# A change to a kernel

A Trainium2 kernel in Tile for eight cores. Each change is traced through the code before it is run; then its result is given, and at the end why.

## The inputs

From the reference program:

~~~python
D_MODEL = 1024
BATCH = 1
SEQ = 256
DEPTH = 2
CHUNK = 64
PLE_DIM = 256
N_MIXERS = 2
N_LAYERS_A = (DEPTH + 1) // 2
N_LAYERS_B = DEPTH // 2
EPS = 1e-6
GMLP_BLOCK = 128
GMLP_DIM = 2 * D_MODEL
GMLP_GROUPS = 8
GMLP_GROUP_DIM = GMLP_DIM // GMLP_GROUPS
MLSTM_INNER = 2 * D_MODEL
MLSTM_HEADS = 8
MLSTM_HEAD_DIM = MLSTM_INNER // MLSTM_HEADS
MLSTM_CONV = 4
QKV_BLOCK = 4
QKV_NBLK = MLSTM_INNER // QKV_BLOCK
D_FF = 2816
N_EXPERTS = 8
TOP_K = 2
kernel_name = 'hybrid_gmlp_mlstm_moe_streaming'
~~~

The reference program's inputs, by name, type and shape, before any split over the cores:

~~~text
x: bfloat16 [1, 256, 1024]
p: bfloat16 [2, 1, 256, 256]
norm_mix: bfloat16 [2, 1024]
norm_ffn: bfloat16 [2, 1024]
norm_ple: bfloat16 [2, 1024]
norm_final: bfloat16 [1024]
ga_w_in: bfloat16 [1, 1024, 4096]
ga_ln_g: bfloat16 [1, 2048]
ga_ln_b: bfloat16 [1, 2048]
ga_w_s: bfloat16 [1, 8, 128, 128]
ga_b_s: bfloat16 [1, 8, 128]
ga_w_out: bfloat16 [1, 2048, 1024]
mb_w_in: bfloat16 [1, 1024, 4096]
mb_conv_w: bfloat16 [1, 4, 2048]
mb_conv_b: bfloat16 [1, 2048]
mb_wq: bfloat16 [1, 512, 4, 4]
mb_wk: bfloat16 [1, 512, 4, 4]
mb_wv: bfloat16 [1, 512, 4, 4]
mb_w_gate: bfloat16 [1, 6144, 16]
mb_b_gate: bfloat16 [1, 16]
mb_norm_g: bfloat16 [1, 2048]
mb_skip: bfloat16 [1, 2048]
mb_w_out: bfloat16 [1, 2048, 1024]
fd_w_gate: bfloat16 [1, 1024, 2816]
fd_w_up: bfloat16 [1, 1024, 2816]
fd_w_down: bfloat16 [1, 2816, 1024]
fe_router: bfloat16 [1, 1024, 8]
fe_w_gate: bfloat16 [1, 8, 1024, 2816]
fe_w_up: bfloat16 [1, 8, 1024, 2816]
fe_w_down: bfloat16 [1, 8, 2816, 1024]
ple_w_proj: bfloat16 [2, 256, 1024]
ple_w_gate: bfloat16 [2, 1024, 1024]
~~~

## The kernel

This version passes the check below. Parts that the changes do not touch are left out, as marked.

~~~python
import concourse.bass as bass
from concourse import mybir
C8 = ("core_a", "core_b", "hbm")
GROUPS = [list(range(8))]
BF = mybir.dt.bfloat16
F32 = mybir.dt.float32
I32 = mybir.dt.int32
ALU = mybir.AluOpType
ACT = mybir.ActivationFunctionType
AX = mybir.AxisListType
EPS = 1e-6
CAP = 128
PBYTES = 39 * 1024
REGIONS = {
    "a": "x_tok h_tok x_oc vg uT ctb vh gT gtmp0 gtmp1 gt1 lbf bsf onf rsw lbr bsr ws wT aT sg0 sg1 vst vsr p_tok t1_0 t1_1",
    "b": "zt sxT xcT qT kT va xmT gpart grecv fe zer Bc ar Mr mrow W PT hn oT o1 gs sgx",
    "c": "x6g th6 s6 hs y esg0 esg1 eat0 eat1 xgf htb hb hrt sel selw swT rtf x5t x6 yout iota lgr",
}
def input_shard_spec():
    return {
        "norm_ffn": (None, C8),
        "norm_ple": (None, C8),
        "norm_final": (C8,),
        "ga_ln_g": (None, C8),
        "ga_ln_b": (None, C8),
        "ga_w_s": (None, C8, None, None),
        "ga_b_s": (None, C8, None),
        "ga_w_out": (None, C8, None),
        "mb_conv_w": (None, None, C8),
        "mb_conv_b": (None, C8),
        "mb_wq": (None, C8, None, None),
        "mb_wk": (None, C8, None, None),
        "mb_wv": (None, C8, None, None),
# ... lines 34 to 42 left out
        "fe_w_down": (None, C8, None, None),
        "ple_w_proj": (None, None, C8),
        "ple_w_gate": (None, None, C8),
    }
def kernel(tc, ins, outs):
    nc = tc.nc
    V, A, P, T, S = nc.vector, nc.scalar, nc.gpsimd, nc.tensor, nc.sync
    out = outs[0]
    from contextlib import ExitStack
    with ExitStack() as st:
        st.enter_context(tc.manual_schedule(engines={mybir.EngineType.PE, mybir.EngineType.Activation, mybir.EngineType.DVE}))
        wp = st.enter_context(tc.sbuf_pool(name="wp", bufs=1))
        sb = st.enter_context(tc.sbuf_pool(name="sb", bufs=1))
        pp = st.enter_context(tc.psum_pool(name="pp", bufs=8))
        def ps(shape, dt=F32):
            return pp.tile(shape, dt, name="ps", tag="ps")
        slots, cursor = {}, {"p": 0, "a": 0, "b": 0, "c": 0}
        region = {n: r for r, names in REGIONS.items() for n in names.split()}
        def sbt(shape, dt, name, tag=None):
            size = 2 if dt == BF else 4
            for d in shape[1:]:
                size *= d
            size = (size + 31) // 32 * 32
            key = tag or name
            if key not in slots:
                r = region.get(key, "p")
                slots[key] = (cursor[r] + (0 if r == "p" else PBYTES), size)
                cursor[r] += size
                assert r != "p" or cursor[r] <= PBYTES, cursor
            off, cap = slots[key]
            assert size <= cap, name
            return sb.tile(shape, dt, name=name, offset=off)
        def wtile(shape, off, name):
            return wp.tile(shape, BF, name=name, offset=off)
        pend = []
        def load(o, i):
            d = S.dma_start(out=o, in_=i)
            for g in pend:
                tc.add_manual_dep(
                    d.ins, g.ins.name,
                    mybir.DependencyInfo(mybir.DependencyClass.Sync, mybir.DependencyReason.DATA), reason="pace")
            return d
        def gate(inst):
            pend.clear()
            pend.append(inst)
        x_tok = sbt([128, 2, 1024], BF, "x_tok")
        for b in range(2):
            S.dma_start(out=x_tok[:, b], in_=ins["x"][0, b * 128:(b + 1) * 128, :])
        prA = sbt([10, 128], BF, "prA")
        A.dma_start(out=prA[0:8], in_=ins["norm_mix"][0].rearrange("(c f) -> c f", f=128))
        A.dma_start(out=prA[8:10], in_=ins["ga_ln_g"].rearrange("l (c f) -> (l c) f", f=128))
        pid = S.partition_id()
        gin = wtile([128, 8, 2, 256], 0, "gin")
        gv = ins["ga_w_in"][0].rearrange("(c p) f -> p c f", p=128)
        for uv in (1, 0):
            S.dma_start(out=gin[:, :, uv, :], in_=gv[:, :, bass.ds(pid * 256 + uv * 2048, 256)])
        ws = sbt([128, 128], BF, "ws")
        S.dma_start(out=ws[:], in_=ins["ga_w_s"][0, 0])
        bsr = sbt([1, 128], BF, "bsr")
        S.dma_start(out=bsr[:], in_=ins["ga_b_s"][0])
        lbr = sbt([1, 256], BF, "lbr")
        S.dma_start(out=lbr[:], in_=ins["ga_ln_b"][:, :])
        gout = wtile([128, 2, 1024], 8192, "gout")
        S.dma_start(out=gout[:], in_=ins["ga_w_out"][0].rearrange("(c p) f -> p c f", p=128))
        x_oc = sbt([128, 2, 128], BF, "x_oc")
        S.dma_start(out=x_oc[:], in_=ins["x"][0, :, bass.ds(pid * 128, 128)].rearrange("(b p) f -> p b f", p=128))
        fdg = wtile([128, 8, 352], 12288, "fdg")
        fdu = wtile([128, 8, 352], 17920, "fdu")
        fdd = wtile([128, 3, 1024], 23552, "fdd")
        S.dma_start(out=fdg[:], in_=ins["fd_w_gate"][0].rearrange("(c p) f -> p c f", p=128))
# ... lines 113 to 115 left out
        V.memset(wsrc[:], 0.0)
        ones = sbt([128, 128], BF, "ones")
        V.memset(ones[:], 1.0)
        onesf = sbt([128, 128], F32, "onesf")
        V.memset(onesf[:], 1.0)
        ident = sbt([128, 128], BF, "ident")
        P.memset(ident[:], 0.0)
        P.affine_select(out=ident[:], in_=ident[:], pattern=[[-1, 128]], compare_op=ALU.not_equal,
                        fill=1.0, base=0, channel_multiplier=1)
        warm = sbt([128, 1], F32, "warm")
        def preload(func):
            A.activation(out=warm[:], in_=epst[:], func=func)
        def busy_pe(n):
            wps = ps([128, 512])
            for _ in range(n):
                T.matmul(wps[:], lhsT=ones[:], rhs=wsrc[:], start=True, stop=True)
        preload(ACT.Sqrt)
        busy_pe(9)
        identf = sbt([128, 128], F32, "identf")
        P.tensor_copy(identf[:], ident[:])
        prB = sbt([20, 128], BF, "prB")
        NF, NP, NM1, CW, CB, NG, SK = 0, 2, 4, 5, 13, 15, 17
        for o, n, src in (
            (NF, 2, ins["norm_ffn"][:, :]),
            (NP, 2, ins["norm_ple"][:, :]),
            (CW, 8, ins["mb_conv_w"][0].rearrange("j (c f) -> (j c) f", f=128)),
            (CB, 2, ins["mb_conv_b"].rearrange("l (c f) -> (l c) f", f=128)),
            (NG, 2, ins["mb_norm_g"].rearrange("l (c f) -> (l c) f", f=128)),
            (SK, 2, ins["mb_skip"].rearrange("l (c f) -> (l c) f", f=128)),
        ):
            P.dma_start(out=prB[o:o + n], in_=src)
        S.dma_start(out=prB[NM1:NM1 + 1], in_=ins["norm_mix"][1:2, bass.ds(pid * 128, 128)])
        gfr = sbt([1, 128], BF, "gfr")
        P.dma_start(out=gfr[:], in_=ins["norm_final"].rearrange("(o f) -> o f", o=1))
        wq4 = sbt([128, 3, 2, 4], BF, "wq4")
        for i, nm in enumerate(("mb_wq", "mb_wk", "mb_wv")):
            P.dma_start(out=wq4[:, i], in_=ins[nm][0].rearrange("(c n) i j -> (n i) c j", c=2))
        bgc = sbt([16, 1], BF, "bgc")
        P.dma_start(out=bgc[:], in_=ins["mb_b_gate"].rearrange("o g -> g o"))
        rtb = sbt([128, 8], BF, "rtb")
        P.dma_start(out=rtb[:], in_=ins["fe_router"][0])
        def load_fd():
            load(fdu[:], ins["fd_w_up"][0].rearrange("(c p) f -> p c f", p=128))
            load(fdd[:, 0:2, :], ins["fd_w_down"][0, 0:256, :].rearrange("(c p) f -> p c f", p=128))
            load(fdd[0:96, 2, :], ins["fd_w_down"][0, 256:352, :])
        pw = [wtile([128, 8, 128], 41984 + l * 2560, f"pw{l}") for l in range(2)]
        pj = [wtile([128, 2, 128], 41984 + l * 2560 + 2048, f"pj{l}") for l in range(2)]
        p_tok = sbt([128, 2, 2, 256], BF, "p_tok")
        def load_ple():
            load(p_tok[:], ins["p"].rearrange("l o (b t) f -> t (l o b) f", b=2).rearrange("t (l b) f -> t l b f", l=2))
            for l in range(2):
                load(pj[l][:], ins["ple_w_proj"][l].rearrange("(c p) f -> p c f", p=128))
                load(pw[l][:], ins["ple_w_gate"][l].rearrange("(c p) f -> p c f", p=128))
        wgt = sbt([128, 3, 2, 16], BF, "wgt")
        min_ = wtile([128, 8, 2, 256], 29696, "min_")
        mout = wtile([128, 2, 1024], 37888, "mout")
        def load_mlstm():
            wgv = ins["mb_w_gate"][0].rearrange("(k r) g -> k r g", k=3)
            for k in range(3):
                load(wgt[:, k], wgv[k, bass.ds(pid * 256, 256), :].rearrange("(c p) g -> p c g", p=128))
            mv = ins["mb_w_in"][0].rearrange("(c p) f -> p c f", p=128)
            for xz in range(2):
                load(min_[:, :, xz, :], mv[:, :, bass.ds(pid * 256 + xz * 2048, 256)])
            load(mout[:], ins["mb_w_out"][0].rearrange("(c p) f -> p c f", p=128))
        NCH, NA = 11, 7
        eg_v = ins["fe_w_gate"][0, 0].rearrange("(c p) f -> p c f", p=128)
        eu_v = ins["fe_w_up"][0, 0].rearrange("(c p) f -> p c f", p=128)
        ed_v = ins["fe_w_down"][0, 0].rearrange("(m p) f -> p m f", p=128)
        chunks = {}
        def load_piece(n):
            for _ in range(n):
                k = sum(len(c) for c in chunks.values())
                if k == 3 * NCH:
                    return
                j, i = divmod(k, 3)
                off = 47104 + j * 12288 if j < NA else (j - NA) * 12288 if j < NA + 3 else 47104 + (j - NA - 3) * 12288
                c = chunks.setdefault(j, [])
                if i < 2:
                    t = wtile([128, 8, 256], off + 4096 * i, f"e{i}_{j}")
                    load(t[:], (eg_v, eu_v)[i][:, :, j * 256:(j + 1) * 256])
                else:
                    t = wtile([128, 2, 1024], off + 8192, f"ed{j}")
                    load(t[:], ed_v[:, 2 * j:2 * j + 2, :])
                c.append(t)
        def rsqrt(o, i, scale=1.0, bias=None):
            A.activation(out=o, in_=i, func=ACT.Sqrt, scale=scale, bias=epst[:] if bias is None else bias)
            V.reciprocal(o, o)
        nt = sbt([128, 4], I32, "nt")
        na = sbt([128, 4], F32, "na")
        nb = sbt([128, 4], F32, "nb")
        def newton_rsqrt(y, v, n):
            t, a, b = nt[:, 0:n], na[:, 0:n], nb[:, 0:n]
            V.tensor_scalar(out=t, in0=v.bitcast(I32), scalar1=1, scalar2=None, op0=ALU.logical_shift_right)
            V.tensor_scalar(out=y.bitcast(I32), in0=t, scalar1=-1.0, scalar2=1597463007.0, op0=ALU.mult, op1=ALU.add)
            for _ in range(2):
                V.tensor_tensor(out=a, in0=y, in1=y, op=ALU.mult)
                V.scalar_tensor_tensor(out=b, in0=a, scalar=-0.5, in1=v, op0=ALU.mult, op1=ALU.mult)
                V.scalar_tensor_tensor(out=y, in0=b, scalar=1.5, in1=y, op0=ALU.add, op1=ALU.mult)
        HB = [slice(0, 128), slice(128, 256)]
        class Norm:
            def __init__(self, gcol, name, smul=1.0):
                self.gcol, self.smul = gcol, smul
                self.xg = sbt([128, 256], BF, "xg")
                self.sq = sbt([128, 256], BF, "sq")
                self.sp = sbt([128, 2], F32, "sp")
                self.x = sbt([128, 256], F32, name, tag="x" + str(int(name[1]) % 2))
                self.hr = sbt([128, 8, 256], BF, "hr", tag="hT")
                self.sr = sbt([128, 8, 2], F32, "sr")
                self.outs = [self.hr, self.sr]
                self.nsem = 3
            def half(self, cc, sems, b, xr):
                h = HB[b]
                V.tensor_scalar(out=self.xg[:, h], in0=xr[b][:], scalar1=self.gcol, scalar2=None, op0=ALU.mult)
                A.activation(out=self.sq[:, h], in_=xr[b][:], func=ACT.Square)
                cc.remote_dma_broadcast_einops(self.hr[:, :, h], self.xg[:, h], remote_sem=sems[b], repeat="R p t -> S p R t")
            def finish(self, cc, sems, xr, fill):
                s_ps = ps([128, 2])
                for b in range(2):
# ... lines 234 to 237 left out
                for b in range(2):
                    A.activation(out=self.x[:, HB[b]], in_=xr[b][:], func=ACT.Copy)
                busy_pe(5)
                if fill:
                    fill()
                cc.wait_inc(sems[0], 16, acquire=[self.hr[:, :, HB[0]]])
                w = cc.wait_inc(sems[1], 16, acquire=[self.hr[:, :, HB[1]]])
                cc.wait_inc(sems[2], 16, acquire=[self.sr[:]])
                return w
        def project(w, a, x, nxt, fill=None, fill2=None, busy=4, after=None):
            send = sbt([128, 8, 256], BF, "send")
            recv = sbt([128, 8, 256], BF, "recv")
            xr = [ps([128, 128]) for _ in range(2)]
            n = len(w)
            with tc.collective(replica_groups=GROUPS, shared_outs=[recv[:]] + [o[:] for o in nxt.outs], sems=2 + nxt.nsem) as cc:
                for b in range(2):
                    if a is not None:
                        ab = a(b)
                    for q in range(2):
                        po = ps([128, 4, 128])
                        for m in range(4):
                            for k in range(n):
                                T.matmul(po[:, m], lhsT=w[k][:, (4 * q + m) * 128:(4 * q + m + 1) * 128], rhs=ab[k],
                                         start=k == 0, stop=k == n - 1)
                        o = send[:, 4 * q:4 * q + 4, HB[b]]
                        if q:
                            A.activation(out=o, in_=po[:], func=ACT.Copy)
                        else:
                            V.tensor_copy(o, po[:])
                    cc.remote_dma_broadcast_einops(recv[:, :, HB[b]], send[:, :, HB[b]], remote_sem=cc.sems[b],
                                                   rearrange="R p S t -> S p R t")
                for b in range(2):
                    T.matmul(xr[b][:], lhsT=identf[:], rhs=x[:, HB[b]], start=True, stop=False)
                busy_pe(busy)
                if fill:
                    fill()
                cc.wait_inc(cc.sems[0], 16, acquire=[recv[:, :, HB[0]]])
                w1 = cc.wait_inc(cc.sems[1], 16, acquire=[recv[:, :, HB[1]]])
                if after:
                    gate(w1)
                    after()
                for b in range(2):
                    for r in range(8):
                        T.matmul(xr[b][:], lhsT=ident[:], rhs=recv[:, r, HB[b]], start=False, stop=r == 7)
                    nxt.half(cc, cc.sems[2:], b, xr)
                return nxt.finish(cc, cc.sems[2:], xr, fill2)
        def rstd_of(sr, act=None):
            v = sbt([128, 2], F32, "rv")
            V.tensor_reduce(out=v[:], in_=sr[:].rearrange("p r b -> p b r"), axis=AX.X, op=ALU.add)
            r = sbt([128, 2], F32, "rstd")
            if act is None:
                newton_rsqrt(r[:], v[:], 2)
            else:
                A.activation(out=r[:], in_=v[:], func=ACT.Sqrt)
                preload(act)
                V.reciprocal(r[:], r[:])
            return r
        def row_of(r):
            rb = sbt([128, 2, 128], F32, "rb")
            r_ps = ps([128, 256])
            for b in range(2):
                V.tensor_scalar(out=rb[:, b], in0=onesf[:], scalar1=r[:, b:b + 1], scalar2=None, op0=ALU.mult)
                T.matmul(r_ps[:, b * 128:(b + 1) * 128], lhsT=rb[:, b], rhs=identf[:], start=True, stop=True)
            row = sbt([128, 256], F32, "row")
            A.activation(out=row[:], in_=r_ps[:], func=ACT.Copy)
            return row
        pa_ps = ps([128, 10], BF)
        T.transpose(pa_ps[:], prA[:], ident[0:10, 0:10])
        pa = sbt([128, 10], F32, "pa")
        h_tok = sbt([128, 2, 1024], BF, "h_tok")
        ss = sbt([128, 2], F32, "ss")
        rs0 = sbt([128, 2], F32, "rs0")
        hT = sbt([128, 8, 256], BF, "hT")
        tps = [[ps([128, 4, 128], BF) for _ in range(2)] for _ in range(2)]
        A.activation(out=h_tok[:, 0], in_=x_tok[:, 0], func=ACT.Square, accum_out=ss[:, 0:1])
        V.scalar_tensor_tensor(out=h_tok[:, 1], in0=x_tok[:, 1], scalar=1.0, in1=x_tok[:, 1], op0=ALU.mult,
                               op1=ALU.mult, accum_out=ss[:, 1:2])
        for b in range(2):
            rsqrt(rs0[:, b:b + 1], ss[:, b:b + 1], 1.0 / 1024)
            V.tensor_scalar(out=h_tok[:, b], in0=x_tok[:, b], scalar1=rs0[:, b:b + 1], scalar2=None, op0=ALU.mult)
        V.tensor_copy(pa[:], pa_ps[:])
        for b in range(2):
            for c in range(8):
                T.transpose(tps[b][c // 4][:, c % 4], h_tok[:, b, c * 128:(c + 1) * 128], ident[:])
            for c in range(8):
                o = hT[:, c, b * 128:(b + 1) * 128]
                if c % 2 and b == 0:
                    A.activation(out=o, in_=tps[b][c // 4][:, c % 4], func=ACT.Copy, scale=pa[:, c:c + 1])
                else:
                    V.tensor_scalar(out=o, in0=tps[b][c // 4][:, c % 4], scalar1=pa[:, c:c + 1], scalar2=None, op0=ALU.mult)
        preload(ACT.Gelu)
        v_ps = [ps([128, 256]) for _ in range(2)]
        vg = sbt([128, 2, 256], F32, "vg")
        vst = sbt([128, 2, 6], F32, "vst")
        for b in range(2):
            for k in range(8):
                T.matmul(v_ps[b][:], lhsT=hT[:, k, b * 128:(b + 1) * 128], rhs=gin[:, k, 1, :], start=k == 0, stop=k == 7)
            A.activation(out=vg[:, b], in_=v_ps[b][:], func=ACT.Gelu)
            V.bn_stats(out=vst[:, b], in_=vg[:, b])
        vsr = sbt([128, 8, 2, 6], F32, "vsr")
        with tc.collective(replica_groups=GROUPS, shared_outs=[vsr[:]], sems=1) as cc:
            inc = cc.remote_dma_broadcast_einops(vsr[:], vst[:], remote_sem=cc.sems[0], repeat="R p b f -> S p R b f")
            w = cc.wait_inc(cc.sems[0], inc, acquire=[vsr[:]])
        gate(w)
        load_fd()
        load_ple()
        x0 = sbt([128, 256], F32, "x0")
        xo_ps = ps([128, 256], BF)
        for b in range(2):
            T.transpose(xo_ps[:, b * 128:(b + 1) * 128], x_oc[:, b], ident[:])
        V.tensor_copy(x0[:], xo_ps[:])
        wT = sbt([128, 128], BF, "wT")
        w_ps = ps([128, 128], BF)
        T.transpose(w_ps[:], ws[:], ident[:])
        V.tensor_copy(wT[:], w_ps[:])
        V.memset(wT[64:128, 0:64], 0.0)
        u_ps = [ps([128, 256]) for _ in range(2)]
        uT = sbt([128, 2, 256], F32, "uT")
        for ct in range(2):
            for k in range(8):
                T.matmul(u_ps[ct][:], lhsT=gin[:, k, 0, ct * 128:(ct + 1) * 128], rhs=hT[:, k, :], start=k == 0, stop=k == 7)
            A.activation(out=uT[:, ct], in_=u_ps[ct][:], func=ACT.Gelu)
        preload(ACT.Sqrt)
        blk = sbt([128, 32], BF, "blk")
        P.memset(blk[:], 1.0)
        P.affine_select(out=blk[:], in_=blk[:], pattern=[[-4, 32]], compare_op=ALU.is_ge, fill=0.0, base=0,
                        channel_multiplier=1)
        P.affine_select(out=blk[:], in_=blk[:], pattern=[[4, 32]], compare_op=ALU.is_ge, fill=0.0, base=3,
                        channel_multiplier=-1)
        cmask = sbt([128, 256], F32, "cmask")
        P.memset(cmask[:], 0.0)
        P.affine_select(out=cmask[:], in_=cmask[:], pattern=[[1, 256]], compare_op=ALU.is_ge, fill=-1e30, base=0,
                        channel_multiplier=-1)
        bd = sbt([128, 3, 2, 32, 4], BF, "bd")
        for i in range(3):
# ... lines 373 to 375 left out
        def bdm(i, ct):
            return bd[:, i, ct].rearrange("p n j -> p (n j)")
        pb = sbt([128, 20], F32, "pb")
        def col(i):
            return pb[:, i:i + 1]
        r_ps = ps([1, 128])
        T.matmul(r_ps[:], lhsT=ones[:, 0:1], rhs=wT[:], start=True, stop=True)
        rsw = sbt([1, 128], F32, "rsw")
        V.tensor_copy(rsw[:], r_ps[:])
        lbf = sbt([1, 256], F32, "lbf")
        P.tensor_copy(lbf[:], lbr[:])
        bsf = sbt([1, 128], F32, "bsf")
        P.tensor_copy(bsf[:], bsr[:])
        ct_ps = ps([128, 2, 128])
        for ct in range(2):
            T.matmul(ct_ps[:, ct], lhsT=lbf[:, ct * 128:(ct + 1) * 128], rhs=rsw[:], start=True, stop=False)
            T.matmul(ct_ps[:, ct], lhsT=onesf[0:1, :], rhs=bsf[:], start=False, stop=True)
        ctb = sbt([128, 2, 128], F32, "ctb")
        A.activation(out=ctb[:], in_=ct_ps[:], func=ACT.Copy)
        busy_pe(3)
        uL = sbt([128, 2, 256], F32, "gtmp0")
        uC = sbt([128, 2, 256], F32, "gtmp1")
        for ct in range(2):
            P.tensor_scalar(out=uL[:, ct], in0=uT[:, ct], scalar1=pa[:, 8 + ct:9 + ct], scalar2=None, op0=ALU.mult)
        for ct in range(2):
            P.tensor_tensor(out=uC[:, ct].rearrange("p (b t) -> p b t", b=2), in0=uT[:, ct].rearrange("p (b t) -> p b t", b=2),
                            in1=ctb[:, ct].unsqueeze(1).broadcast_to([128, 2, 128]), op=ALU.mult)
        vh = sbt([128, 2, 256], BF, "vh")
        mv2 = sbt([128, 2, 2], F32, "mv2")
        vrv = sbt([128, 2], F32, "vrv")
        vrs = sbt([128, 2], F32, "vrs")
        for b in range(2):
            V.bn_aggr(out=mv2[:, b], in_=vsr[:, :, b, :])
        V.tensor_scalar(out=vrv[:], in0=mv2[:, :, 1], scalar1=EPS, scalar2=None, op0=ALU.add)
        newton_rsqrt(vrs[:], vrv[:], 2)
        gT = sbt([128, 2, 256], BF, "gT")
        gt1 = sbt([128, 2, 2, 128], F32, "gt1")
        for b in range(2):
            V.tensor_scalar(out=vh[:, b], in0=vg[:, b], scalar1=mv2[:, b, 0:1], scalar2=vrs[:, b:b + 1],
                            op0=ALU.subtract, op1=ALU.mult)
        for b in range(2):
            mx = ps([128, 2, 128])
            for ct in range(2):
                T.matmul(mx[:, ct], lhsT=vh[:, b, ct * 128:(ct + 1) * 128], rhs=wT[:], start=True, stop=True)
            V.tensor_tensor(out=gt1[:, b], in0=mx[:], in1=uL[:, :, HB[b]], op=ALU.mult)
            V.tensor_tensor(out=gT[:, :, HB[b]], in0=gt1[:, b], in1=uC[:, :, HB[b]], op=ALU.add)
        bdT = sbt([128, 6, 128], BF, "bdT")
        Gw = sbt([128, 2, 2, 16], BF, "Gw")
        def fill0():
            pb_ps = ps([128, 20], BF)
            T.transpose(pb_ps[:, 0:19], prB[0:19], ident[0:19, 0:19])
            V.tensor_copy(pb[:, 0:19], pb_ps[:, 0:19])
            for i in range(3):
                t_ps = ps([128, 2, 128], BF)
                for ct in range(2):
                    T.transpose(t_ps[:, ct], bdm(i, ct), ident[:])
                V.tensor_copy(bdT[:, 2 * i:2 * i + 2], t_ps[:])
        bq = sbt([128, 2, 128], BF, "bq")
        dg = sbt([128, 4, 2, 128], BF, "dg")
        b8 = sbt([16, 1], F32, "b8")
        def fill1():
            V.tensor_scalar(out=bq[:], in0=bd[:, 0].rearrange("p c n j -> p c (n j)"), scalar1=1.0 / 16, scalar2=None, op0=ALU.mult)
            for j in range(4):
                for ct in range(2):
                    V.tensor_scalar(out=dg[:, j, ct], in0=ident[:], scalar1=col(CW + 2 * j + ct), scalar2=None, op0=ALU.mult)
            V.tensor_scalar(out=b8[:], in0=bgc[:], scalar1=0.125, scalar2=None, op0=ALU.mult)
        n1 = Norm(col(NF), "x1")
        w = project([gout[:, 0], gout[:, 1]], lambda b: [gT[:, ct, HB[b]] for ct in range(2)], x0, n1, fill0, fill1)
        gate(w)
        load_mlstm()
        load_piece(3)
        hr, sr, x1 = n1.hr, n1.sr, n1.x
        FT = [(0, 128), (128, 128), (256, 96)]
        aT = sbt([128, 3, 256], BF, "aT")
        gps = []
        for m, (f0, fn) in enumerate(FT):
            g_ps = ps([128, 2, 256])
            gps.append(g_ps)
            for i, wt in enumerate((fdg, fdu)):
                for k in range(8):
                    T.matmul(g_ps[0:fn, i], lhsT=wt[:, k, f0:f0 + fn], rhs=hr[:, k, :], start=k == 0, stop=k == 7)
                if (m, i) == (0, 0):
                    row = row_of(rstd_of(sr, ACT.Silu))
            if m == 2:
                busy_pe(4)
            for q in (m,):
                qn, q_ps = FT[q][1], gps[q]
                t1 = sbt([128, 256], F32, f"t1_{q % 2}")
                V.tensor_tensor(out=t1[0:qn], in0=q_ps[0:qn, 0], in1=row[0:qn], op=ALU.mult)
                sg = sbt([128, 256], F32, f"sg{q % 2}")
                A.activation(out=sg[0:qn], in_=t1[0:qn], func=ACT.Silu)
                V.tensor_tensor(out=sg[0:qn], in0=sg[0:qn], in1=row[0:qn], op=ALU.mult)
                V.tensor_tensor(out=aT[0:qn, q], in0=sg[0:qn], in1=q_ps[0:qn, 1], op=ALU.mult)
        emb = []
        def fill2():
            pT = sbt([128, 2, 2, 256], BF, "pT")
            for l in range(2):
                for c in range(2):
                    pt2 = ps([128, 2, 128], BF)
                    for b in range(2):
                        T.transpose(pt2[:, b], p_tok[:, l, b, c * 128:(c + 1) * 128], ident[:])
                    A.activation(out=pT[:, l, c].rearrange("p (b t) -> p b t", b=2), in_=pt2[:], func=ACT.Copy)
            for l in range(2):
                e_ps = ps([128, 2, 128])
                for b in range(2):
                    for k in range(2):
                        T.matmul(e_ps[:, b], lhsT=pT[:, l, k, b * 128:(b + 1) * 128], rhs=pj[l][:, k], start=k == 0, stop=k == 1)
                e = sbt([128, 2, 128], F32, f"emb{l}")
                A.activation(out=e[:], in_=e_ps[:], func=ACT.Copy, scale=0.5)
                emb.append(e)
            gate(w)
            load_mlstm()
            load_piece(3)
        n2 = Norm(col(NP), "x2", 4.0)
        w = project([fdd[0:fn, m] for m, (f0, fn) in enumerate(FT)],
                    lambda b: [aT[0:fn, m, HB[b]] for m, (f0, fn) in enumerate(FT)], x1, n2, fill2, None, 0,
                    lambda: load_piece(1))
        gate(w)
        load_piece(2)
        hr, sr, x2 = n2.hr, n2.sr, n2.x
        def ple(l, hr, sr, dt, use):
            g_ps = [ps([128, 128]) for _ in range(2)]
            for b in range(2):
                for k in range(8):
                    T.matmul(g_ps[b][:], lhsT=hr[:, k, HB[b]], rhs=pw[l][:, k], start=k == 0, stop=k == 7)
            busy_pe(3)
            r = rstd_of(sr)
            th = sbt([128, 2, 128], F32, "th")
            t2 = sbt([128, 2, 128], dt, f"t2_{l}")
            for b in range(2):
                A.activation(out=th[:, b], in_=g_ps[b][:], func=ACT.Tanh, scale=r[:, b:b + 1])
            preload(ACT.Sqrt)
            for b in range(2):
                V.scalar_tensor_tensor(out=t2[:, b], in0=th[:, b], scalar=1.0, in1=emb[l][:, b], op0=ALU.add, op1=ALU.mult)
                use(b, t2[:, b])
        n3 = Norm(col(NM1), "x3")
        x_ps = [ps([128, 128]) for _ in range(2)]
        with tc.collective(replica_groups=GROUPS, shared_outs=[o[:] for o in n3.outs], sems=3) as cc:
            for b in range(2):
                T.matmul(x_ps[b][:], lhsT=identf[:], rhs=x2[:, HB[b]], start=True, stop=False)
            def use3(b, t2):
                T.matmul(x_ps[b][:], lhsT=t2, rhs=ident[:], start=False, stop=True)
                n3.half(cc, cc.sems, b, x_ps)
            ple(0, hr, sr, BF, use3)
            w = n3.finish(cc, cc.sems, x_ps, None)
        gate(w)
        load_piece(3)
        hr, sr, x3 = n3.hr, n3.sr, n3.x
        G_ps = ps([128, 2, 2, 16])
# ... lines 525 to 538 left out
        for ct in range(2):
            m_ps = ps([128, 256])
            m_pss.append(m_ps)
            for k in range(8):
                T.matmul(m_ps[:], lhsT=min_[:, k, 0, ct * 128:(ct + 1) * 128], rhs=hr[:, k, :], start=k == 0, stop=k == 7)
            if ct == 0:
                row = row_of(rstd_of(sr, ACT.Silu))
        for ct in range(2):
            V.tensor_tensor(out=xmT[:, ct, 4:260], in0=m_pss[ct][:], in1=row[:], op=ALU.mult)
        busy_pe(2)
        xcT = sbt([128, 2, 256], BF, "xcT")
        for ct in range(2):
# ... lines 551 to 555 left out
        for j in range(2):
            v_ps = ps([128, 256])
            vv.append(v_ps)
            for ct in range(2):
                T.matmul(v_ps[:, ct * 128:(ct + 1) * 128], lhsT=xmT[:, ct, 4 + j * 128:4 + (j + 1) * 128], rhs=bdm(2, ct),
                         start=True, stop=True)
        ga_ps = ps([16, 256])
        for ct in range(2):
            T.matmul(ga_ps[:], lhsT=Gw[:, 1, ct], rhs=xmT[:, ct, 4:260], start=ct == 0, stop=False)
        for ct in range(2):
            T.matmul(ga_ps[:], lhsT=Gw[:, 0, ct], rhs=xcT[:, ct], start=False, stop=ct == 1)
        gpart = sbt([16, 256], F32, "gpart")
        V.tensor_scalar(out=gpart[:], in0=ga_ps[:], scalar1=b8[:], scalar2=None, op0=ALU.add)
        grecv = sbt([8, 2, 256], F32, "grecv")
        with tc.collective(replica_groups=GROUPS, shared_outs=[grecv[:]], sems=1) as cc:
            inc = cc.remote_dma_broadcast_einops(grecv[:], gpart[:], remote_sem=cc.sems[0], rearrange="R (g S) f -> S R g f")
            w = cc.wait_inc(cc.sems[0], inc, acquire=[grecv[:]])
        gate(w)
        load_piece(5)
        sxT = sbt([128, 2, 256], F32, "sxT")
        for ct in range(2):
            P.tensor_scalar(out=sxT[:, ct], in0=xcT[:, ct], scalar1=hsk[:, ct:ct + 1], scalar2=None, op0=ALU.mult)
        qT = sbt([128, 2, 256], BF, "qT")
        kT = sbt([128, 2, 256], BF, "kT")
        for ct in range(2):
            q_ps = ps([128, 2, 256])
            T.matmul(q_ps[:, 0], lhsT=bq[:, ct], rhs=xcT[:, ct], start=True, stop=True)
            T.matmul(q_ps[:, 1], lhsT=bdm(1, ct), rhs=xcT[:, ct], start=True, stop=True)
            A.activation(out=qT[:, ct], in_=q_ps[:, 0], func=ACT.Copy)
            V.tensor_copy(kT[:, ct], q_ps[:, 1])
        preload(ACT.Softplus)
        for j in range(2):
            V.tensor_copy(va[:, j, 0:256], vv[j][:])
        gg = ps([128, 2, 256])
        for g in (1, 0):
            T.matmul(gg[:, g], lhsT=onesf[0:8, :], rhs=grecv[:, g], start=True, stop=True)
        sT = [ps([128, 256]) for _ in range(2)]
# ... lines 593 to 596 left out
        def z_proj(ct):
            for k in range(8):
                T.matmul(z_pss[ct][:], lhsT=min_[:, k, 1, ct * 128:(ct + 1) * 128], rhs=hr[:, k, :], start=k == 0, stop=k == 7)
        z_proj(0)
        fe = sbt([128, 256], F32, "fe")
        A.activation(out=fe[:], in_=gg[:, 1], func=ACT.Softplus, scale=-1.0)
        preload(ACT.Exp)
        zer = sbt([128, 256], F32, "zer")
# ... lines 605 to 614 left out
        acol = sbt([128, 4], F32, "acol")
        A.activation(out=acol[:, 0:2], in_=col_ps[:, 0:2], func=ACT.Copy)
        z_proj(1)
        mrow = sbt([1, 256], F32, "mrow")
        P.tensor_tensor(out=mrow[:], in0=Mr[0:1], in1=Bc[0:1], op=ALU.subtract)
        PT = sbt([128, 2, 256], BF, "PT")
        W = sbt([128, 2, 256], F32, "W")
# ... lines 622 to 630 left out
        for j in range(2):
            T.matmul(mc_ps[:, j:j + 1], lhsT=mrow[:, HB[j]], rhs=onesf[0:1, 0:1], start=True, stop=True)
        A.activation(out=acol[:, 2:4], in_=mc_ps[:], func=ACT.Exp, scale=-1.0)
        gs = sbt([128, 2, 256], F32, "gs")
        sgx = sbt([128, 2, 256], F32, "sgx")
        for ct in range(2):
            A.activation(out=zt[:, ct], in_=zt[:, ct], func=ACT.Tanh, scale=0.5)
        preload(ACT.Sqrt)
        for ct in range(2):
            A.activation(out=gs[:, ct], in_=zt[:, ct], func=ACT.Identity, scale=hng[:, ct:ct + 1], bias=hng[:, ct:ct + 1])
        def skip_term(ct):
            V.scalar_tensor_tensor(out=sgx[:, ct], in0=zt[:, ct], scalar=1.0, in1=sxT[:, ct], op0=ALU.add, op1=ALU.mult)
        qn_ps = ps([128, 2])
        n_ps = [ps([128, 256]) for _ in range(2)]
        for i in range(2):
            for j in range(i + 1):
                T.matmul(n_ps[i][:], lhsT=PT[:, j, HB[i]], rhs=va[:, j, 0:256], start=j == 0, stop=j == i)
            for j in range(i + 1):
                T.matmul(qn_ps[:, i:i + 1], lhsT=PT[:, j, HB[i]], rhs=va[:, j, 256:257], start=j == 0, stop=j == i)
        busy_pe(8)
        hn = sbt([128, 2, 256], BF, "hn")
        nst = sbt([128, 2, 6], F32, "nst")
# ... lines 653 to 662 left out
        A.activation(out=den[:], in_=den[:], func=ACT.Sqrt)
# ... lines 664 to 670 left out
        for i in range(2):
            hT_ps = ps([128, 2, 128], BF)
            for ct in range(2):
                T.transpose(hT_ps[:, ct], hn[:, i, ct * 128:(ct + 1) * 128], ident[:])
            V.tensor_tensor(out=o1[:, :, HB[i]], in0=hT_ps[:], in1=gs[:, :, HB[i]], op=ALU.mult)
            V.tensor_tensor(out=oT[:, :, HB[i]], in0=o1[:, :, HB[i]], in1=sgx[:, :, HB[i]], op=ALU.add)
# ... lines 677 to 681 left out
        class Route:
            outs, nsem = [lgr, hrt], 3
            def __init__(self):
                self.xgf = sbt([128, 256], F32, "xgf")
                self.hb = sbt([128, 256], BF, "hb")
                self.sq = sbt([128, 256], BF, "sq")
                self.htb = sbt([128, 2, 128], BF, "htb")
                self.lgp = sbt([128, 18], F32, "lgp")
            def half(self, cc, sems, b, xr):
                h = HB[b]
                A.activation(out=self.hb[:, h], in_=xr[b][:], func=ACT.Copy, scale=col(NF + 1))
                V.tensor_scalar(out=self.xgf[:, h], in0=xr[b][:], scalar1=col(NF + 1), scalar2=None, op0=ALU.mult)
            def finish(self, cc, sems, xr, fill):
                for b in range(2):
                    A.activation(out=self.sq[:, HB[b]], in_=xr[b][:], func=ACT.Square)
                ht_ps = [ps([128, 128], BF) for _ in range(2)]
                lg_ps = ps([128, 9, 2])
                for b in range(2):
                    T.transpose(ht_ps[b][:], self.hb[:, HB[b]], ident[:])
                    V.tensor_copy(self.htb[:, b], ht_ps[b][:])
                    T.matmul(lg_ps[:, 0:8, b], lhsT=self.xgf[:, HB[b]], rhs=rtf[:], start=True, stop=True)
                for b in range(2):
                    T.matmul(lg_ps[:, 8:9, b], lhsT=self.sq[:, HB[b]], rhs=ones[:, 0:1], start=True, stop=True)
                V.tensor_copy(self.lgp[:].rearrange("p (e b) -> p e b", b=2), lg_ps[:])
                cc.remote_dma_broadcast_einops(lgr[:], self.lgp[:], remote_sem=sems[0], repeat="R p f -> S p R f")
                cc.remote_dma_broadcast_einops(hrt[:], self.htb[:], remote_sem=sems[1], repeat="R p b f -> S p R b f")
                for b in range(2):
                    A.activation(out=x4[:, HB[b]], in_=xr[b][:], func=ACT.Copy)
                busy_pe(8)
                cc.wait_inc(sems[0], 16, acquire=[lgr[:]])
                return cc.wait_inc(sems[1], 16, acquire=[hrt[:]])
        w = project([mout[:, 0], mout[:, 1]], lambda b: [oT[:, ct, HB[b]] for ct in range(2)], x3, Route(),
                    after=lambda: load_piece(1))
        gate(w)
        load_piece(100)
        big = sbt([128, 8, 8], BF, "big")
        P.memset(big[:], 0.0)
        P.affine_select(out=big[:], in_=big[:], pattern=[[1, 8], [-1, 8]], compare_op=ALU.not_equal, fill=1.0, base=0,
                        channel_multiplier=0)
        oh = sbt([128, 8], BF, "oh")
        S.dma_start(out=oh[:], in_=big[:].rearrange("p r e -> p (r e)")[:, bass.ds(pid * 8, 8)])
        triu = sbt([128, 128], BF, "triu")
        P.affine_select(out=triu[:], in_=ones[:], pattern=[[1, 128]], compare_op=ALU.is_gt, fill=0.0, base=0,
                        channel_multiplier=-1)
        iota = sbt([128, CAP], F32, "iota")
        P.iota(iota[:], pattern=[[1, CAP]], base=0, channel_multiplier=0, allow_small_or_imprecise_dtypes=True)
        ls = sbt([128, 9, 2], F32, "ls")
        V.tensor_reduce(out=ls[:].rearrange("p e b -> p (e b)"), in_=lgr[:].rearrange("p r f -> p f r"), axis=AX.X, op=ALU.add)
        top = sbt([128, 2, 8], F32, "top")
        r4 = sbt([128, 2], F32, "rstd")
        A.activation(out=r4[:], in_=ls[:, 8], func=ACT.Sqrt, scale=1.0 / 1024, bias=epst[:])
        preload(ACT.Silu)
        for b in range(2):
            V.max(out=top[:, b], in_=ls[:, 0:8, b])
        V.reciprocal(r4[:], r4[:])
        lo8 = sbt([128, 8, 2], F32, "lo8")
        V.tensor_tensor(out=lo8[:], in0=ls[:, 0:8, :], in1=oh[:].unsqueeze(2).broadcast_to([128, 8, 2]), op=ALU.mult)
        lo = sbt([128, 2], F32, "lo")
        V.tensor_reduce(out=lo[:], in_=lo8[:].rearrange("p e b -> p b e"), axis=AX.X, op=ALU.add)
# ... lines 741 to 756 left out
        for q in range(2):
            hs_ps = ps([128, 4, CAP])
            hs_pss.append(hs_ps)
            for c in range(4):
                for b in range(2):
                    T.matmul(hs_ps[:, c], lhsT=hrt[:, q * 4 + c, b], rhs=selb[:, b], start=b == 0, stop=b == 1)
        hs = sbt([128, 8, CAP], BF, "hs")
        for q in range(2):
            V.tensor_copy(hs[:, q * 4:q * 4 + 2], hs_pss[q][:, 0:2])
            A.activation(out=hs[:, q * 4 + 2:q * 4 + 4], in_=hs_pss[q][:, 2:4], func=ACT.Copy)
        y_ps = [ps([CAP, 512]) for _ in range(2)]
        ats = []
        def down(j):
            for m in range(2):
                for hh in range(2):
                    T.matmul(y_ps[hh][:], lhsT=ats[j][:, m], rhs=chunks[j][2][:, m, hh * 512:(hh + 1) * 512],
                             start=j == 0 and m == 0, stop=j == NCH - 1 and m == 1)
        for j in range(NCH):
            g, u, d = chunks[j]
            gu = ps([128, 4, CAP])
            for i, wt in enumerate((g, u)):
                for m in range(2):
                    for k in range(8):
                        T.matmul(gu[:, i * 2 + m], lhsT=wt[:, k, m * 128:(m + 1) * 128], rhs=hs[:, k], start=k == 0, stop=k == 7)
            if j > 0:
                down(j - 1)
            if j == 1:
                tt = sbt([128, 2], F32, "tt")
                V.tensor_tensor(out=tt[:], in0=top[:, :, 0], in1=top[:, :, 1], op=ALU.add)
                V.scalar_tensor_tensor(out=tt[:], in0=lo[:], scalar=2.0, in1=tt[:], op0=ALU.mult, op1=ALU.subtract)
                V.tensor_tensor(out=tt[:], in0=tt[:], in1=r4[:], op=ALU.mult)
                A.activation(out=tt[:], in_=tt[:], func=ACT.Tanh, scale=0.5)
                V.tensor_scalar(out=tt[:], in0=tt[:], scalar1=0.5, scalar2=0.5, op0=ALU.mult, op1=ALU.add)
                selw = sbt([128, 2, CAP], BF, "selw")
                swT = sbt([CAP, 256], BF, "swT")
                sw_ps = ps([CAP, 2, 128], BF)
                for b in range(2):
                    V.tensor_scalar(out=selw[:, b], in0=selb[:, b], scalar1=tt[:, b:b + 1], scalar2=None, op0=ALU.mult)
                    T.transpose(sw_ps[:, b], selw[:, b], ident[:])
                V.tensor_copy(swT[:].rearrange("p (b t) -> p b t", b=2), sw_ps[:])
                x4_ps = ps([128, 2, 128])
                gf_ps = ps([128, 128])
                T.matmul(gf_ps[:], lhsT=ones[0:1, :], rhs=gfr[:], start=True, stop=True)
                gfb = sbt([128, 128], F32, "gfb")
                V.tensor_copy(gfb[:], gf_ps[:])
            sg = sbt([128, 2, CAP], F32, f"esg{j % 2}")
            A.activation(out=sg[:], in_=gu[:, 0:2], func=ACT.Silu)
            at = sbt([128, 2, CAP], BF, f"eat{j % 2}")
            V.tensor_tensor(out=at[:], in0=sg[:], in1=gu[:, 2:4], op=ALU.mult)
            ats.append(at)
        down(NCH - 1)
        y = sbt([CAP, 1024], BF, "y")
        A.activation(out=y[:, 0:512], in_=y_ps[0][:], func=ACT.Copy)
        V.tensor_copy(y[:, 512:], y_ps[1][:])
        n5 = Norm(col(NP + 1), "x5", 4.0)
        x5t = sbt([128, 2, 128], F32, "x5t")
        project([y[:]], lambda b: [swT[:, HB[b]]], x4, n5)
        hr, sr, x5 = n5.hr, n5.sr, n5.x
        x5_ps = ps([128, 2, 128])
        for b in range(2):
            T.matmul(x5_ps[:, b], lhsT=x5[:, b * 128:(b + 1) * 128], rhs=identf[:], start=True, stop=True)
        A.activation(out=x5t[:], in_=x5_ps[:], func=ACT.Copy)
        x6 = sbt([128, 2, 128], F32, "x6")
        x6g = sbt([128, 2, 128], BF, "x6g")
# ... lines 821 to 825 left out
            def use6(b, t2):
                V.tensor_tensor(out=x6[:, b], in0=x5t[:, b], in1=t2, op=ALU.add)
                V.tensor_tensor(out=x6g[:, b], in0=x6[:, b], in1=gfb[:], op=ALU.mult)
                A.activation(out=th6[:, b], in_=x6[:, b], func=ACT.Square, accum_out=s6[:, b:b + 1])
                cc.remote_dma_broadcast_einops(yr[:, :, b], x6g[:, b], remote_sem=cc.sems[b], repeat="R p f -> S p R f")
# ... lines 831 to 841 left out
        S.dma_start(out=out[0, 0:128, :], in_=yo[:, 0].rearrange("p r f -> p (r f)"))
        V.tensor_scalar(out=yo[:, 1], in0=yr[:, :, 1], scalar1=r6[:, 1:2], scalar2=None, op0=ALU.mult)
        S.dma_start(out=out[0, 128:256, :], in_=yo[:, 1].rearrange("p r f -> p (r f)"))
~~~

## The check

Each version is built for the chip and then run in the instruction-level simulator with its race detector on. The run must end, and the outputs must be finite and agree with the reference within bounds. A version can fail by a data race, a semaphore race, a deadlock, NaN or inf, wrong values, a read of memory that it has not written, or a refusal by the build. The simulator fills memory that was never written with NaN and refuses most reads of bytes that still belong to an earlier tile. Tile gives a tile its slot at its first write; tiles of one tag take their slots in the order in which the code first writes them, while other ready work may be reordered; a deadlock over slots is found when the kernel is built.

## Change 1, to the kernel above

~~~diff
--- before.py
+++ after.py
@@ -131,6 +131,12 @@
                 T.matmul(wps[:], lhsT=ones[:], rhs=wsrc[:], start=True, stop=True)
         preload(ACT.Sqrt)
         busy_pe(9)
+        big = sbt([128, 8, 8], BF, "big")
+        P.memset(big[:], 0.0)
+        P.affine_select(out=big[:], in_=big[:], pattern=[[1, 8], [-1, 8]], compare_op=ALU.not_equal, fill=1.0, base=0,
+                        channel_multiplier=0)
+        oh = sbt([128, 8], BF, "oh")
+        S.dma_start(out=oh[:], in_=big[:].rearrange("p r e -> p (r e)")[:, bass.ds(pid * 8, 8)])
         identf = sbt([128, 128], F32, "identf")
         P.tensor_copy(identf[:], ident[:])
         prB = sbt([20, 128], BF, "prB")
@@ -161,11 +167,11 @@
         pw = [wtile([128, 8, 128], 41984 + l * 2560, f"pw{l}") for l in range(2)]
         pj = [wtile([128, 2, 128], 41984 + l * 2560 + 2048, f"pj{l}") for l in range(2)]
         p_tok = sbt([128, 2, 2, 256], BF, "p_tok")
-        def load_ple():
-            load(p_tok[:], ins["p"].rearrange("l o (b t) f -> t (l o b) f", b=2).rearrange("t (l b) f -> t l b f", l=2))
-            for l in range(2):
-                load(pj[l][:], ins["ple_w_proj"][l].rearrange("(c p) f -> p c f", p=128))
-                load(pw[l][:], ins["ple_w_gate"][l].rearrange("(c p) f -> p c f", p=128))
+        def load_ple(l):
+            if l == 0:
+                load(p_tok[:], ins["p"].rearrange("l o (b t) f -> t (l o b) f", b=2).rearrange("t (l b) f -> t l b f", l=2))
+            load(pj[l][:], ins["ple_w_proj"][l].rearrange("(c p) f -> p c f", p=128))
+            load(pw[l][:], ins["ple_w_gate"][l].rearrange("(c p) f -> p c f", p=128))
         wgt = sbt([128, 3, 2, 16], BF, "wgt")
         min_ = wtile([128, 8, 2, 256], 29696, "min_")
         mout = wtile([128, 2, 1024], 37888, "mout")
@@ -340,7 +346,6 @@
             w = cc.wait_inc(cc.sems[0], inc, acquire=[vsr[:]])
         gate(w)
         load_fd()
-        load_ple()
         x0 = sbt([128, 256], F32, "x0")
         xo_ps = ps([128, 256], BF)
         for b in range(2):
@@ -442,8 +447,9 @@
         n1 = Norm(col(NF), "x1")
         w = project([gout[:, 0], gout[:, 1]], lambda b: [gT[:, ct, HB[b]] for ct in range(2)], x0, n1, fill0, fill1)
         gate(w)
+        load_ple(0)
         load_mlstm()
-        load_piece(3)
+        load_piece(1)
         hr, sr, x1 = n1.hr, n1.sr, n1.x
         FT = [(0, 128), (128, 128), (256, 96)]
         aT = sbt([128, 3, 256], BF, "aT")
@@ -467,28 +473,24 @@
                 V.tensor_tensor(out=sg[0:qn], in0=sg[0:qn], in1=row[0:qn], op=ALU.mult)
                 V.tensor_tensor(out=aT[0:qn, q], in0=sg[0:qn], in1=q_ps[0:qn, 1], op=ALU.mult)
         emb = []
-        def fill2():
-            pT = sbt([128, 2, 2, 256], BF, "pT")
-            for l in range(2):
-                for c in range(2):
-                    pt2 = ps([128, 2, 128], BF)
-                    for b in range(2):
-                        T.transpose(pt2[:, b], p_tok[:, l, b, c * 128:(c + 1) * 128], ident[:])
-                    A.activation(out=pT[:, l, c].rearrange("p (b t) -> p b t", b=2), in_=pt2[:], func=ACT.Copy)
-            for l in range(2):
-                e_ps = ps([128, 2, 128])
-                for b in range(2):
-                    for k in range(2):
-                        T.matmul(e_ps[:, b], lhsT=pT[:, l, k, b * 128:(b + 1) * 128], rhs=pj[l][:, k], start=k == 0, stop=k == 1)
-                e = sbt([128, 2, 128], F32, f"emb{l}")
-                A.activation(out=e[:], in_=e_ps[:], func=ACT.Copy, scale=0.5)
-                emb.append(e)
-            gate(w)
-            load_mlstm()
-            load_piece(3)
+        def emb_prep(l):
+            for c in range(2):
+                pt2 = ps([128, 2, 128], BF)
+                for b in range(2):
+                    T.transpose(pt2[:, b], p_tok[:, l, b, c * 128:(c + 1) * 128], ident[:])
+                A.activation(out=pT[:, l, c].rearrange("p (b t) -> p b t", b=2), in_=pt2[:], func=ACT.Copy)
+            e_ps = ps([128, 2, 128])
+            busy_pe(2)
+            for b in range(2):
+                for k in range(2):
+                    T.matmul(e_ps[:, b], lhsT=pT[:, l, k, b * 128:(b + 1) * 128], rhs=pj[l][:, k], start=k == 0, stop=k == 1)
+            e = sbt([128, 2, 128], F32, f"emb{l}")
+            A.activation(out=e[:], in_=e_ps[:], func=ACT.Copy, scale=0.5)
+            emb.append(e)
+        pT = sbt([128, 2, 2, 256], BF, "pT")
         n2 = Norm(col(NP), "x2", 4.0)
         w = project([fdd[0:fn, m] for m, (f0, fn) in enumerate(FT)],
-                    lambda b: [aT[0:fn, m, HB[b]] for m, (f0, fn) in enumerate(FT)], x1, n2, fill2, None, 0,
+                    lambda b: [aT[0:fn, m, HB[b]] for m, (f0, fn) in enumerate(FT)], x1, n2, lambda: emb_prep(0), None, 2,
                     lambda: load_piece(1))
         gate(w)
         load_piece(2)
@@ -571,7 +573,9 @@
             inc = cc.remote_dma_broadcast_einops(grecv[:], gpart[:], remote_sem=cc.sems[0], rearrange="R (g S) f -> S R g f")
             w = cc.wait_inc(cc.sems[0], inc, acquire=[grecv[:]])
         gate(w)
-        load_piece(5)
+        load_piece(1)
+        load_ple(1)
+        load_piece(3)
         sxT = sbt([128, 2, 256], F32, "sxT")
         for ct in range(2):
             P.tensor_scalar(out=sxT[:, ct], in0=xcT[:, ct], scalar1=hsk[:, ct:ct + 1], scalar2=None, op0=ALU.mult)
@@ -714,12 +718,6 @@
                     after=lambda: load_piece(1))
         gate(w)
         load_piece(100)
-        big = sbt([128, 8, 8], BF, "big")
-        P.memset(big[:], 0.0)
-        P.affine_select(out=big[:], in_=big[:], pattern=[[1, 8], [-1, 8]], compare_op=ALU.not_equal, fill=1.0, base=0,
-                        channel_multiplier=0)
-        oh = sbt([128, 8], BF, "oh")
-        S.dma_start(out=oh[:], in_=big[:].rearrange("p r e -> p (r e)")[:, bass.ds(pid * 8, 8)])
         triu = sbt([128, 128], BF, "triu")
         P.affine_select(out=triu[:], in_=ones[:], pattern=[[1, 128]], compare_op=ALU.is_gt, fill=0.0, base=0,
                         channel_multiplier=-1)
@@ -794,7 +792,7 @@
                     V.tensor_scalar(out=selw[:, b], in0=selb[:, b], scalar1=tt[:, b:b + 1], scalar2=None, op0=ALU.mult)
                     T.transpose(sw_ps[:, b], selw[:, b], ident[:])
                 V.tensor_copy(swT[:].rearrange("p (b t) -> p b t", b=2), sw_ps[:])
-                x4_ps = ps([128, 2, 128])
+                emb_prep(1)
                 gf_ps = ps([128, 128])
                 T.matmul(gf_ps[:], lhsT=ones[0:1, :], rhs=gfr[:], start=True, stop=True)
                 gfb = sbt([128, 128], F32, "gfb")
~~~

### Trace

1. The hunks in order.
 - `big`/`oh` move from the router to just after `busy_pe(9)`: Pool memset and select, then an S DMA.
 - `load_ple()` becomes `load_ple(l)`: `p_tok` for both layers when l is 0, then `pj[l]` and `pw[l]`.
 - The call after `load_fd()` goes. `load_ple(0)` comes after the first project, where the pieces fall from 3 to 1.
 - `fill2` becomes `emb_prep(l)`. The second `load_mlstm()` and three pieces go, `pT` is made outside, and the second project gets `emb_prep(0)` and busy 2.
 - After the gate collective: `load_piece(1)`, `load_ple(1)`, `load_piece(3)`.
 - In the expert loop at j == 1, `x4_ps` gives way to `emb_prep(1)`.

2. `big` and `oh`. Neither name is in REGIONS, so both lie in region "p" before and after the move. `big` is 8·8·2 = 128 bytes and `oh` is 16 padded to 32, so the total is unchanged. `pid` is set earlier, by `pid = S.partition_id()`. The DMA source is 64 elements per partition, and `bass.ds(pid * 8, 8)` ends at 64 for pid 7. `big` is written by Pool before the DMA reads it, and `oh` by the DMA before the `lo8` multiply. Closed: same names, same bytes, writer before reader.

3. Expert pieces. Before Route the new counts are 1+1+2+3+1+3 = 11, then 1 in `after`, making 12. `load_piece(100)` then runs k = 12..32 and stops at 33. For k = 12, j = 4, offset 47104 + 49152 = 96256. For k = 21, j = 7, offset 0, over `gin`, as before. For k = 30, j = 10, offset 47104 again, over chunk 0. In the old code k was 18 at the same call, so pieces 21 and above were also issued inside it. All eleven chunks still fill in order with three parts each. The reuse of dense-weight bytes keeps its place.

4. Weights of the second mixer. Does removing the second `load_mlstm()` leave something unwritten? The first call, after the first project, still writes `wgt`, `min_` and `mout` in full, before use. Only a repeat is lost. Closed.

5. `pw` and `pj`. Layer 0 sits at 41984..44544, layer 1 at 44544..47104, and chunk 0 starts at 47104. `pj[0]` and `pw[0]` are loaded before `emb_prep(0)` and `ple(0)`. `pj[1]` and `pw[1]` are loaded after the gate collective, before `emb_prep(1)`. No overlap, and each is written before it is read.

6. `emb` and `pT`. `emb_prep(0)` appends entry 0 before `ple(0)` reads `emb[0]`. `emb_prep(1)` appends entry 1 at j == 1, before the last PLE. `pT` is not in REGIONS, so it is in "p", where nothing overlays it. The lambda runs after `pT` is bound. Closed.

7. PSUM at j == 1. The unused `x4_ps` was never written, so it never took a slot. New tiles are two `pt2`, `e_ps` and the busy tile; around them stand the two `y_ps` and a `gu`. `pt2` is evacuated by ACT, `e_ps` by ACT, and the busy tile has no reader. `down(j - 1)` has already written `y_ps`. Live tiles at that point are `y_ps` ×2, `gu` of j = 1, `sw_ps`, then `pt2` ×2, `e_ps`, busy: eight, each later one able to wait for an evacuation ahead of it. No cycle found here.

8. `p_tok`: who holds its bytes until j == 1? It is named in REGIONS "a". Regions a, b and c each start from their own zero cursor and all add the same PBYTES (`cursor[r] + (0 if r == "p" else PBYTES)`), so they overlay. Slots in "a" in order of `sbt` calls: `x_tok` 0..4096, `ws` 4096..4352, `bsr` ..4608, `lbr` ..5120, `x_oc` ..5632, `p_tok` (2·2·256·2 = 2048) 5632..7680. Lines 113 to 115 are left out and could shift this only if they allocate an "a" name.

9. Region b against that span. Printed sizes: `xmT` at least 260·2·2 = 1040, padded 1056, if bf16; `xcT` 1024, `gpart` 1024, `grecv` 2048, `sxT` 2048, `qT` and `kT` 1024 each, `fe` 1024, `zer` 1024, `W`, `gs` and `sgx` 2048 each. The cursor is contiguous from 0 and the total passes 7680 well before the end, so some b tile covers every byte of `p_tok` whatever the hidden declarations are. With `va` at 2·257·2 padded to 1056, `grecv` is 4160..6208 and `sxT` 6208..8256; without it `sxT` is 5152..7200. Both orders hit 5632..7680.

10. Does the old code meet this overlap? There the last read of `p_tok` was the `fill2` transposes in the second project, ahead of every region-b write, so release came first. In the new code `T.transpose(pt2[:, b], p_tok[:, l, b, ...])` with l = 1 runs at j == 1 of the expert loop, after all of region b.

11. Following the wait. A tile's release depends on all of its accessors, so the first write of `sxT` (Pool) or `grecv` (remote DMA) over those bytes must wait for the layer-1 transposes. PE is in `manual_schedule`, so those transposes stay at their place in the PE order, behind `gg` (which reads `grecv`) and the transposes and matmuls leading to Route. `sxT` feeds `sgx`, then `oT`, then the third project, then `hs`, then the gate/up matmuls of j = 0, all ahead of `emb_prep(1)` on PE. So the b write waits for the transpose and the transpose waits for the b write.

12. Could the read instead go through and find foreign bytes? That needs the b tile to take the bytes while `p_tok` still has an accessor; step 3's chunk 10, issued in the code before chunk 0's reads and yet correct, indicates that a new tile at an offset waits for the old tile's later readers. The cycle is therefore what comes first.

13. Forecast. The moved mask, piece counts, weights and PSUM close. The late read of `p_tok` layer 1 keeps a region-a tile alive across region b, and the slot wait closes on itself on every schedule. The build is expected to find a deadlock; a refused stale read is the lesser possibility.

Verdict before the run: it deadlocks (chance of passing: 4 in 100).

### Result

The version deadlocked.

~~~text
concourse.bass_interp.DeadlockException: Deadlock detected!
Tile grecv_914 (needed by I-915, InstRemoteDMABroadcastHostgenTriggerAnt from kernel.py::572) is waiting for a slot of tag 'offset=44096 bytes=2048 bufs=1 align_bytes=32' of pool 'sb' (bufs=1); live tiles on the bytes of that tag's free slots: p_tok_186.
Tile sxT_929 (needed by I-930, InstTensorScalarPtr from kernel.py::581) is waiting for a slot of tag 'offset=46144 bytes=2048 bufs=1 align_bytes=32' of pool 'sb' (bufs=1); live tiles on the bytes of that tag's free slots: p_tok_186.
If tiles on the same bytes must be live at the same time, give one of them other bytes, for example with offset= or a larger ring window.
Core 0, ins I-917, InstRemoteDMABroadcastHostgenTriggerAnt from kernel.py::573 deadlocked waiting for instruction I-915, InstRemoteDMABroadcastHostgenTriggerAnt from kernel.py::572 to complete in instruction I-917
Core 0, ins I-918, InstRemoteWaitInc from kernel.py::574 deadlocked waiting for instruction I-917, InstRemoteDMABroadcastHostgenTriggerAnt from kernel.py::573 to complete in instruction I-918
Core 0, ins I-918, InstRemoteWaitInc from kernel.py::574 deadlocked waiting for instruction I-915, InstRemoteDMABroadcastHostgenTriggerAnt from kernel.py::572 to start in instruction I-918
Core 0, ins I-920, InstDMACopy from kernel.py::79 deadlocked waiting for instruction I-918, InstRemoteWaitInc from kernel.py::574 to complete in instruction I-920
Core 0, ins I-921, InstDMACopy from kernel.py::79 deadlocked waiting for instruction I-918, InstRemoteWaitInc from kernel.py::574 to complete in instruction I-921
Core 0, ins I-948, InstMatm
~~~

## Trying a fix

Steps 8 to 11 found this. `grecv_914` at 44096 is PBYTES 39936 plus 4160, `sxT_929` at 46144 is plus 6208, and both wait on `p_tok_186`. With `p_tok` left on these bytes, layer 1's transposes must end before the region-b tiles on them are written; `pT` can carry them without new bytes. The message is cut at `InstMatm`.

~~~diff
--- before.py
+++ after.py
@@ -474,10 +474,13 @@
                 V.tensor_tensor(out=aT[0:qn, q], in0=sg[0:qn], in1=q_ps[0:qn, 1], op=ALU.mult)
         emb = []
+        def p_prep():
+            for l in range(2):
+                for c in range(2):
+                    pt2 = ps([128, 2, 128], BF)
+                    for b in range(2):
+                        T.transpose(pt2[:, b], p_tok[:, l, b, c * 128:(c + 1) * 128], ident[:])
+                    A.activation(out=pT[:, l, c].rearrange("p (b t) -> p b t", b=2), in_=pt2[:], func=ACT.Copy)
+            emb_prep(0)
         def emb_prep(l):
-            for c in range(2):
-                pt2 = ps([128, 2, 128], BF)
-                for b in range(2):
-                    T.transpose(pt2[:, b], p_tok[:, l, b, c * 128:(c + 1) * 128], ident[:])
-                A.activation(out=pT[:, l, c].rearrange("p (b t) -> p b t", b=2), in_=pt2[:], func=ACT.Copy)
             e_ps = ps([128, 2, 128])
             busy_pe(2)
@@ -491,5 +494,5 @@
         n2 = Norm(col(NP), "x2", 4.0)
         w = project([fdd[0:fn, m] for m, (f0, fn) in enumerate(FT)],
-                    lambda b: [aT[0:fn, m, HB[b]] for m, (f0, fn) in enumerate(FT)], x1, n2, lambda: emb_prep(0), None, 2,
+                    lambda b: [aT[0:fn, m, HB[b]] for m, (f0, fn) in enumerate(FT)], x1, n2, p_prep, None, 2,
                     lambda: load_piece(1))
         gate(w)
~~~

All reads of `p_tok` now end in the second project, before region b is written. `pT` already holds both layers in region "p" and nothing overlays it, so no space total changes. The second project's fill takes four `pt2` tiles, each evacuated by ACT, as the passing kernel did; at j == 1 fewer PSUM tiles remain. The late `pj[1]` load and expert projection stay. The remaining risk is a fault hidden behind the deadlock, in the changed load order or PSUM. Chance of passing: 87 in 100.

The patched version passed the check.

The run confirms that ending the `p_tok` reads in the second project clears the deadlock; the patched version was not run on a chip. The patch removes the cycle itself and writes no explicit wait. It gives up one part of the change, the late layer-1 transposes, and keeps the late `pj[1]` load and projection. The moved `oh` load and the new piece counts were not tested alone.

## Why change 1 failed

The message shows one half: `grecv` and `sxT` cannot take bytes on which `p_tok` is live, and a tile stays live until its last use has run. The other half comes from the code, since the message is cut: the layer-1 transposes read only `p_tok` and `ident`, but PE is in `manual_schedule`, and they stand in its order behind the matmuls into `gg`, which read `grecv`, and behind the work that needs `sxT`. With that PE order kept, reordering on the other engines cannot open the cycle; moving the transposes forward does. Before the change `fill2` read both layers of `p_tok` in the second project, ahead of the region-b tiles on its bytes, and the later code read only `emb` and `pw`.

On a chip. The build stops while the instructions are being ordered, so no program exists and nothing reaches a chip.

The trace in hindsight. Steps 8, 9 and 11 decided it, and they hold. Step 9's branch with `va` is what the message's offsets give, though the declarations are partly left out. Step 8 assumed that the omitted lines name no region-a tile; the message confirms only that `p_tok` lies on both slots. Step 12 inferred from chunk 10 that a new tile waits for the old one's later readers, and the result confirms it. Step 7's finding of no PSUM cycle at j == 1 is borne out only in part: the patched version still takes `e_ps` and the busy tile there, but its two `pt2` tiles have moved to the second project. No second fault showed.

To carry over. When a read of a tile is moved later in a kernel that overlays regions by offset, list every tile written on the same bytes before the new place of the read, and check whether that read depends on any of them, for example by its data, by its place in an engine's fixed order, or by the order in which tiles of its output's tag take their slots.
